# A change to a kernel

A Trainium2 kernel in raw Bass. Each change is traced through the code before it is run; then its result is given, and at the end why.

## The inputs

From the reference program:

~~~python
D_MODEL = 2048
BATCH = 1
SEQ = 128
DEPTH = 1
DEC_BATCH = 1
DEC_SEQ = 256
PAST_LEN = 128
GRID_W = 64
D_MIX = D_MODEL
SSD_WIDTH = D_MIX // 2
SSD_HEAD_DIM = 64
SSD_HEADS = SSD_WIDTH // SSD_HEAD_DIM
SSD_GROUPS = 2
SSD_STATE = 128
SSD_CONV_W = 5
SSD_CHUNK = 128
SSD_CONV_CH = SSD_WIDTH + 2 * SSD_GROUPS * SSD_STATE
RWKV_WIDTH = D_MIX - SSD_WIDTH
RWKV_HEAD_DIM = 64
RWKV_HEADS = RWKV_WIDTH // RWKV_HEAD_DIM
DECAY_LORA = 64
ICLR_LORA = 64
GATE_LORA = 160
N_SSD_IN = 2 * SSD_WIDTH + 2 * SSD_GROUPS * SSD_STATE + 2 * SSD_HEADS
N_RWKV_IN = 3 * RWKV_WIDTH + 2 * DECAY_LORA + ICLR_LORA + GATE_LORA
N_IN = N_SSD_IN + N_RWKV_IN
RWKV_SPLITS = [RWKV_WIDTH, 2 * RWKV_WIDTH, 3 * RWKV_WIDTH, 3 * RWKV_WIDTH + DECAY_LORA,
               3 * RWKV_WIDTH + 2 * DECAY_LORA, 3 * RWKV_WIDTH + 2 * DECAY_LORA + ICLR_LORA]
N_EXPERTS = 16
EC_CAPACITY = 2
EXPERT_FF = 1024
N_MOD = 6
NORM_EPS = 1e-6
GN_EPS = 64e-5
DECAY_SCALE = 0.606531
POS_BASE = 10000.0
~~~

The reference program's inputs, by name, type and shape:

~~~text
x_prompt: float32 [1, 128, 2048]
x_sample: float32 [1, 256, 2048]
state_ssd_fwd: float32 [1, 1, 16, 64, 128]
state_ssd_bwd: float32 [1, 1, 16, 64, 128]
state_rwkv_fwd: float32 [1, 1, 16, 64, 64]
state_rwkv_bwd: float32 [1, 1, 16, 64, 64]
c: float32 [1, 2048]
c_ctx: float32 [2048]
w_ada: float32 [1, 2048, 12288]
b_ada: float32 [1, 12288]
norm_mix_g: float32 [1, 2048]
norm_ffn_g: float32 [1, 2048]
w_in: float32 [1, 2048, 6016]
w_out: float32 [1, 2048, 2048]
ssd_conv_w: float32 [1, 5, 1536]
ssd_conv_b: float32 [1, 1536]
ssd_A_log: float32 [1, 2, 16]
ssd_dt_bias: float32 [1, 2, 16]
ssd_D: float32 [1, 16]
ssd_norm_g: float32 [1, 1024]
rwkv_mu: float32 [1, 3424]
rwkv_w0: float32 [1, 2, 1024]
rwkv_w_up: float32 [1, 2, 64, 1024]
rwkv_a0: float32 [1, 1024]
rwkv_a_up: float32 [1, 64, 1024]
rwkv_g_up: float32 [1, 160, 1024]
rwkv_k_k: float32 [1, 1024]
rwkv_k_a: float32 [1, 1024]
rwkv_r_k: float32 [1, 16, 64]
rwkv_ln_g: float32 [1, 1024]
rwkv_ln_b: float32 [1, 1024]
router_w: float32 [1, 2048, 16]
exp_w_gate: float32 [1, 16, 2048, 1024]
exp_w_up: float32 [1, 16, 2048, 1024]
exp_w_down: float32 [1, 16, 1024, 2048]
final_norm_g: float32 [2048]
~~~

## The kernel

This version passes the check below. Parts that the changes do not touch are left out, as marked.

~~~python
import math
from contextlib import ExitStack
import numpy as np
import concourse.bass as bass
from concourse import mybir
F32 = mybir.dt.float32
F32R = mybir.dt.float32r
ALU = mybir.AluOpType
ACT = mybir.ActivationFunctionType
AX = mybir.AxisListType
P = 128
D = 2048
KC = D // P
LC, LS = 128, 256
T = LC + LS
# ... lines 16 to 27 left out
Q = 64
NCH = T // Q
# ... lines 30 to 36 left out
def constants():
# ... lines 38 to 48 left out
    one = np.ones((P, Q))
    for d in range(2):
        before = (s < u) if d == 0 else (s > u)
        after = (s > u) if d == 0 else (s < u)
        upto = after | (s == u)
        pieces[f"e1_{d}"] = np.concatenate([one, before, before], 1)
        pieces[f"e2_{d}"] = np.concatenate([upto, one, after], 1)
        top = (r < Q)[:, None]
        pieces[f"x_{d}"] = np.concatenate([top | upto, one], 1)
# ... lines 58 to 87 left out
def program(nc, I, O, table, stop="all"):
    ctx = ExitStack()
    sem = {}
    def S(name):
        if name not in sem:
            sem[name] = nc.alloc_semaphore(name)
        return sem[name]
# ... lines 95 to 101 left out
        ps = [ctx.enter_context(nc.psum_tensor(f"bank{n}", [P, 512], F32)) for n in range(8)]
# ... lines 103 to 327 left out
def ssd_shared(nc, I, S, sb, ps, par, modT, gain, xT, C, cond, hT, lora, w_narrow, mixed, w_xz, wa, w_in, B, Cm, Btok, BC, d_cum, d_ea, seg, eac, whole, tokq, cin, acc, sig):
    COLS = [(2048 + n * P, P) for n in range(4)] + [(N_SSD_IN + 3072, P), (N_SSD_IN + 3264, P)]
    with ExitStack() as st:
# ... lines 331 to 356 left out
        def _(sp):
            def load_scalars():
                with nc.allow_non_contiguous_dma(reason="per-head scalars"):
                    for t in range(TILES):
                        rows = slice(t * 2 * HEADS, (t + 1) * 2 * HEADS)
# ... lines 362 to 401 left out
        def _(pe):
            def project(n, done):
                pe.wait_ge(loaded[n], 16)
                for k in range(KC):
# ... lines 406 to 409 left out
                    if (n, k) == (3, 6):
                        pe.wait_ge(S("dt_rows"), 1)
                        for t in range(TILES):
                            rows = slice(t * 2 * HEADS, (t + 1) * 2 * HEADS)
# ... lines 414 to 447 left out
            for k in range(KC):
                rows = slice(32 * (k % 4), 32 * (k % 4) + 32)
                pe.matmul(ps[1][rows, 0:P], shift[:, k], w_narrow[:, k], start=(k < 4), stop=(k >= KC - 4))
            for k in range(KC):
                rows = slice(32 * (k % 4), 32 * (k % 4) + 32)
# ... lines 453 to 496 left out
        def _(act):
# ... lines 498 to 518 left out
            def lora_in(n):
                b = ps[(4, 4, 2)[n]]
                rows = slice(0, LW[n])
# ... lines 522 to 536 left out
            for n in range(4):
# ... lines 538 to 541 left out
                out_of(cin[:, n % 2, 2:130], slice(0, P), ps[BANK[n]], 0, LC, n + 1 if n < 3 else None)
                out_of(cin[:, n % 2, 134:390], slice(0, P), ps[BANK[n]], LC, T, n + 1 if n < 3 else None).then_inc(S("bc_in"), 1)
# ... lines 544 to 557 left out
        def _(dve):
# ... lines 559 to 562 left out
            link(nc.vector.tensor_reduce(back[:, 2:5], of, AX.X, ALU.add))
            link(nc.vector.tensor_reduce(back[:, 0:1], back[:, 2:5], AX.X, ALU.add))
            link(nc.vector.tensor_scalar(back[:, 1:2], back[:, 0:1], -2.0, 1.0, ALU.mult, ALU.add))
            link(nc.vector.tensor_reduce(fold[:], C("ident").rearrange("p (j r) -> p r j", j=4)[:, 0:2, :], AX.X, ALU.add))
# ... lines 567 to 629 left out
            for h in range(2):
                rows = slice(h * HD, (h + 1) * HD)
# ... lines 632 to 841 left out
                if c % 2:
                    dve.wait_ge(S("adah_T"), c // 2 + 1)
                    ada_column(nc, ps[4], par, modT, 2 + c // 2).then_inc(S("adah_col"), 1)
                assert link.n == STEPS
            turns(dve, body)
def ssd_norm(nc, S, ps, par, C, mixed, sq, rstd):
    HG = KC // 4
    def scalar(act):
        for k in range(PAIRS):
            if k >= 2:
                act.wait_ge(S("gn_sum"), k - 1)
            nc.scalar.activation(sq[k % 2][:], mixed[:, k], ACT.Square).then_inc(S("gn_sq"), 1)
        act.wait_ge(S("gn_mean"), 1)
        for g in range(2):
            ins = nc.scalar.sqrt(rstd[g][:], rstd[g][:])
        ins.then_inc(S("gn_root"), 1)
    def tensor(pe):
        for k in range(PAIRS):
            pe.wait_ge(S("gn_sq"), k + 1)
            pe.matmul(ps[k // HG][:, 0:T], C("ones"), sq[k % 2][:], start=(k % HG == 0), stop=(k % HG == HG - 1)).then_inc(S("gn_sum"), 1)
    def vector(dve):
        dve.wait_ge(S("gn_sum"), PAIRS)
        for g in range(2):
            ins = nc.vector.tensor_scalar(rstd[g][:], ps[g][:, 0:T], 1.0 / (HG * P), EPS, ALU.mult, ALU.add)
        ins.then_inc(S("gn_mean"), 1)
        dve.wait_ge(S("gn_root"), 1)
        for g in range(2):
            ins = nc.vector.reciprocal(rstd[g][:], rstd[g][:])
        ins.then_inc(S("gn_rstd"), 1)
        dve.wait_ge(S("gn_rstd"), 1)
        for k in range(PAIRS):
            ins = nc.vector.scalar_tensor_tensor(mixed[:, k], mixed[:, k], par[:, G_SSD + k:G_SSD + k + 1], rstd[k // HG][:], ALU.mult, ALU.mult)
        ins.then_inc(S("gn_done"), 1)
        dve.wait_ge(S("gn_done"), 1)
    return scalar, tensor, vector
TAIL = 3
def tail_weights(rows):
    return [rows[:, n * D + 1024:(n + 1) * D].rearrange("p (k c) -> p k c", c=P) for n in range(TAIL)]
def rwkv(nc, I, O, table, S, sb, ps, cst, par, modT, gain, xT, C, hT, mixed, lora, spare):
    w_in = I["w_in"].rearrange("l (k p) n -> p (l k) n", p=P)
    w_out = I["w_out"].rearrange("l (k p) n -> p (l k) n", p=P)
    w_up = I["rwkv_w_up"].rearrange("l d r n -> (l d r) n")
    a_up, g_up = I["rwkv_a_up"][0], I["rwkv_g_up"][0]
    with ExitStack() as st:
        w = sb(st, "w_rkv", [P, 3, KC // 2, P])
        lw = sb(st, "lw", [P, 3, P])
        raw = sb(st, "raw_rkv", [P, 3, T + 3])
        sh = sb(st, "sh", [P, T + 1])
        mu = sb(st, "mu_rkv", [P, 2, 24])
        omk = sb(st, "omk", [P, PAIRS])
        reset = sb(st, "reset64", [P, T])
        r, k, kk, ka, a, g, rk, bonus, t0, yc, rstd = (sb(st, n, [P, T]) for n in ("r", "k", "kk", "ka", "a", "g", "rk", "bonus", "t0", "yc", "gn_rstd"))
        v = sb(st, "v", [P, Q + T])
        sg = sb(st, "sg", [P, 2, T])
        ex = [sb(st, "ex", [P, 3, T]), spare[:].rearrange("p k c -> p (k c)")[:, 0:3 * T].rearrange("p (j t) -> p j t", j=3)]
        wl = sb(st, "wl", [P, 2 * NCH])
        wls = sb(st, "wls", [Q, 2, 2 * NCH])
        s0 = sb(st, "s0", [P, 2, HD])
        fin = sb(st, "fin_r", [Q, 2, P])
        fo = sb(st, "fo", [P, 2, HD])
        M1 = [sb(st, f"M1_{d}", [P, NCH, 3, Q]) for d in range(2)]
        M2 = [sb(st, f"M2_{d}", [P, NCH, 3, Q]) for d in range(2)]
        W1 = [sb(st, f"W1_{d}", [P, NCH, 3, Q]) for d in range(2)]
        WX = [sb(st, f"WX_{d}", [P, 4 * NCH * Q]) for d in range(2)]
        WI = [sb(st, f"WI_{d}", [P, 3, NCH * Q]) for d in range(2)]
        VS = [sb(st, f"VS_{d}", [P, NCH, 2, HD]) for d in range(2)]
        W2 = [x[:, 0:3 * NCH * Q].rearrange("p (c j q) -> p c j q", c=NCH, j=3) for x in WX]
        P1 = [x[:, 3 * NCH * Q:].rearrange("p (c q) -> p c q", c=NCH) for x in WX]
        XX = [x[:].rearrange("p (h c q) -> p h c q", h=2, c=NCH) for x in WX]
        X, XT, CT = ([x[:, j].rearrange("p (c q) -> p c q", c=NCH) for x in WI] for j in range(3))
        PU = [x[:, 1:3].rearrange("p j q -> p (j q)").rearrange("p (c q) -> p c q", c=NCH) for x in WI]
        w_loaded = [S(f"w_loaded{n}") for n in range(3)]
        w_tail = tail_weights(hT.rearrange("p k t -> p (k t)"))
        norm_scalar, norm_tensor, norm_vector = ssd_norm(nc, S, ps, par, C, mixed, (t0, rk), (yc, rstd))
        block = st.enter_context(nc.Block())
        HP = (slice(0, Q), slice(Q, P))
        XX_PARTS = ((0, 4), (4, NCH))
        XX_BANK = (((2, 0), (1, 5)), ((3, 4), (2, 0)))
        SEQ = (((0, 1), (2, 3, 4, 5)), ((1, 0), (5, 4, 3, 2)))
        states = [I["state_rwkv_fwd"].rearrange("b l h v k -> (b l h v) k"), I["state_rwkv_bwd"].rearrange("b l h v k -> (b l h v) k")]
# ... lines 922 to 927 stand in the diff
                    for part in range(2):
                        seq = SEQ[d][part]
                        if rnd < 2 or part == 1:
                            yield rnd, 2 * d + part, d, seq[rnd], seq[rnd + 1] if rnd + 1 < len(seq) else None
        def feed_bank(i):
            return 3 if i < 6 and i % 2 == 0 else 6
        def out_chunk(p, i):
            return 6 * (p - PAIRS + 2) + i if isinstance(p, int) and p >= PAIRS - 2 else None
        def turns(eng, body):
            for p in range(PAIRS):
                body(p, p > 0, min(PAIRS - 1 - p, 2))
        @block.sync
        def _(sp):
            def load_half(p, m):
                if 6 * p + m >= 5:
                    sp.wait_ge(S("w_used"), 6 * p + (m - 2))
                    sp.sem_inc(S("w_held"), 1)
                j, half = m % 6 // 2, m % 2
                n = out_chunk(p, m - 12) if m >= 12 else None
                if n is None:
                    src = w_in[:, half * (KC // 2):(half + 1) * (KC // 2), bass.ds((p + m // 6) * P + (N_SSD_IN + 1024 * j), P)]
                else:
                    src = w_out[:, 0:KC // 2, n * P:(n + 1) * P]
                sp.dma_start(w[:, m % 3], src).then_inc(w_loaded[m % 3], 16)
            def load_decay(p):
                sp.dma_start(lw[:, 0], w_up[:, bass.ds(p * P + 0, P)]).then_inc(S("lw_loaded"), 16)
                sp.dma_start(lw[0:64, 1], a_up[:, bass.ds(p * P + 0, P)]).then_inc(S("lw_loaded"), 16)
            def load_gate(p):
                sp.dma_start(lw[:, 2], g_up[0:P, bass.ds(p * P + 0, P)]).then_inc(S("lg_loaded"), 16)
                sp.dma_start(lw[64:96, 1], g_up[P:P + 32, bass.ds(p * P + 0, P)]).then_inc(S("lg_loaded"), 16)
            def load_states(p):
                for d in range(2):
                    sp.dma_start(s0[:, d], states[d][bass.ds(p * P + 0, P), :]).then_inc(S("s0_loaded"), 16)
            def store_states(p):
                sp.wait_ge(S("fo_ready"), p + 1)
                for d in range(2):
                    sp.dma_start(finals[d][bass.ds(p * P + 0, P), :], fo[:, d]).then_inc(S("fo_out"), 16)
            def body(p, prev, more):
                for m in range(12, 15):
                    load_half(p, m)
                if more:
                    sp.wait_ge(S("w1_in"), p + 1)
                    load_decay(p + 1)
                    sp.wait_ge(S("s0_in"), p + 1)
                    load_states(p + 1)
                if prev:
                    store_states(p - 1)
                load_half(p, 15)
                if more:
                    sp.wait_ge(S("g_in"), p + 1)
                    load_gate(p + 1)
                load_half(p, 16)
                load_half(p, 17)
            for m in range(2, 5):
                load_half(0, m)
            load_decay(0)
            load_gate(0)
            load_states(0)
            for m in range(5, 12):
                load_half(0, m)
            turns(sp, body)
            for n in range(TAIL):
                sp.dma_start(w_tail[n], w_out[:, KC // 2:KC, n * P:(n + 1) * P]).then_inc(S("tail_loaded"), 16)
            store_states(PAIRS - 1)
            sp.wait_ge(S("fo_out"), 32 * PAIRS)
        @block.gpsimd
        def _(pool):
            ahead(pool, S, "P1_in0", "P1_in1", "XX_ready0", "XX_ready1")
            nc.gpsimd.memset(raw[:], 0.0)
            nc.gpsimd.memset(v[:], 0.0)
            for d in range(2):
                nc.gpsimd.memset(VS[d][:], 0.0)
            nc.gpsimd.memset(reset[:], 1.0).then_inc(S("reset_ones"), 1)
            pool.wait_ge(S("reset_ones"), 1)
            nc.gpsimd.memset(c6(reset[:])[:, :, 0:1], 0.0)
            i2 = C("i2").unsqueeze(1).to_broadcast([P, NCH, Q])
            for d in range(2):
                nc.gpsimd.tensor_copy(M1[d][:, :, 0], i2)
                ins = nc.gpsimd.tensor_copy(M2[d][:, :, 1], i2)
            ins.then_inc(S("rwkv_fixed"), 1)
# ... lines 1008 to 1016 left out
        def _(pe):
# ... lines 1018 to 1061 left out
            def gate(p):
                pe.wait_ge(S("bonus_ready"), p + 1)
                pe.wait_ge(S("lg_loaded"), (p + 1) * 32)
                pe.wait_ge(S("wl_ready"), 2 * p + 2)
                for h in range(2):
                    at = T + h * 2 * NCH
                    pe.matmul(ps[7][0:Q, at:at + 2 * NCH], C("ident")[:, h * Q:(h + 1) * Q], wl[:], start=True, stop=True)
                small(7, lw[:, 2], lora[:, 2], None, stop=False)
                small(7, lw[64:96, 1], lora[64:96, 1], "g_in", start=False)
            def mean(q):
                pe.wait_ge(S("y_read"), q + 1)
                pe.wait_ge(S("sig_out"), 3 * min(q + 2, PAIRS))
                small(7, C("blk"), yc[:], "mean_in")
            def variance(q):
                pe.wait_ge(S("yc_sq"), q + 1)
                small(7, C("blk"), rstd[:], "var_in")
            AHEAD = (2, 4, 8, 11)
            per_level = ((0, 2, 0, 4), (0, 2, 0, 4), (0, 2, 0, 3), (0, 2, 0, 2), (0, 4, 0, 2))
            FED = [AHEAD[3] + sum(sum(per_level, ())[:n]) for n in range(21)]
            ROUND = (40, 42, 45, 48)
            def turn(p):
                pe.wait_ge(S("shifted"), 3 * p + 3)
                pe.wait_ge(S("s0_loaded"), (p + 1) * 32)
                for c in range(NCH):
                    pe.transpose(ps[4 + c // 4][:, c % 4 * P:(c % 4 + 1) * P], v[:, c * Q:c * Q + P], C("ident"))
                for d in range(2):
                    mm = pe.transpose(ps[5][0:HD, (2 + d) * P:(3 + d) * P], s0[:, d], C("ident"))
                mm.then_inc(S("s0_in"), 1)
            def body(p, prev, more):
                def chunk_product(bank, out, lhsT, rhs):
                    return pe.matmul(ps[bank][out], lhsT, rhs, start=True, stop=True)
                pe.wait_ge(S("hats0"), 4 * p + 4)
                hold()
                for c in range(NCH):
                    for h in range(2):
                        mm = chunk_product(c // 2, (HP[h], slice((c % 2) * 192, (c % 2 + 1) * 192)), M2[0][HP[h], c, 2], M1[0][HP[h], c])
                mm.then_inc(S("E1_in0"), 1)
                feed(p, 0, AHEAD[0])
                pe.wait_ge(S("hats1"), 4 * p + 4)
                pe.wait_ge(S("VS_ready"), p + 1)
                if prev:
                    pe.wait_ge(S("fo_ready"), p)
                hold()
                for c in range(NCH):
                    for h in range(2):
                        chunk_product(5, (HP[1 - h], slice(c * Q, (c + 1) * Q)), M2[1][HP[h], c, 2], M1[1][HP[h], c, 2])
                    for h in range(2):
                        mm = chunk_product(3 + c // 3, (HP[h], slice(c % 3 * P, (c % 3 + 1) * P)), M2[1][HP[h], c, 2], M1[1][HP[h], c, 0:2])
                mm.then_inc(S("E1_in1"), 1)
                if prev:
                    mean(p - 1)
                feed(p, AHEAD[0], AHEAD[1])
                for d in range(2):
                    pe.wait_ge(S(f"W1_ready{d}"), 3 * p + 3)
                hold()
                for c in range(NCH):
                    for d in range(2):
                        for h in range(2):
                            mm = chunk_product(3 * d + c // 2, (HP[(h + d) % 2], slice((c % 2) * 192, (c % 2 + 1) * 192)), M1[d][HP[h], c, 2], M2[d][HP[h], c])
                mm.then_inc(S("E2_in"), 1)
                feed(p, AHEAD[1], AHEAD[1] + 2)
                if prev:
                    variance(p - 1)
                feed(p, AHEAD[1] + 2, AHEAD[2])
                for d in range(2):
                    pe.wait_ge(S(f"W2_ready{d}"), 3 * p + 3)
                hold()
                for c in range(NCH):
                    for d in range(2):
                        for h in range(2):
                            mm = chunk_product(3 * d, (HP[(h + 1 + d) % 2], slice(c * Q, (c + 1) * Q)), M1[d][HP[h], c, 2], M2[d][HP[h], c, 2])
                mm.then_inc(S("XT_in"), 1)
                feed(p, AHEAD[2], AHEAD[3] - 1)
                pe.wait_ge(S("rk"), p + 1)
                pe.wait_ge(S("sig_out"), 3 * p + 3)
                if prev:
                    pe.wait_ge(S("var_read"), p)
                small(7, C("blk"), rk[:], "bonus_sum")
                feed(p, AHEAD[3] - 1, AHEAD[3])
                for n in range(1, 6):
# ... lines 1142 to 1147 stand in the diff
                                mm = pe.matmul(ps[3 * d][HP[1 - h], c * Q:(c + 1) * Q], CT[d][HP[h], c], X[d][HP[h], c], start=True, stop=True)
                        mm.then_inc(S(f"P1_in{d}"), 1)
                        feed(p, FED[4 * (n - 1) + d], FED[4 * (n - 1) + d + 1])
                        if d == 1 and n in (3, 4) and more:
# ... lines 1152 to 1164 stand in the diff
                            feed(p, f0, f0 + 2)
                            gate(p)
                            f0 += 2
                        feed(p, f0, f1)
                    if n in (2, 3) and more:
                        front(p + 1, 2 * n - 4)
                for d in range(2):
                    pe.wait_ge(S(f"X_final{d}"), p + 1)
                hold()
                for c in range(NCH):
                    for d in range(2):
                        for h in range(2):
                            at = HP[(h + d) % 2]
                            mm = chunk_product(3 * d + c // 4, (HP[h], slice((c % 4) * P, (c % 4 + 1) * P)), X[d][at, c], W2[d][at, c, 0:2])
                mm.then_inc(S("PU_in"), 1)
                feed(p, FED[20], ROUND[0])
                for d in range(2):
                    pe.wait_ge(S(f"PU_out{d}"), p + 1)
                    hold()
                    for part, (c0, c1) in enumerate(XX_PARTS):
                        if (d, part) == (1, 1):
                            pe.wait_ge(S("XX_ready0"), 4 * p + 2 + 1)
                        for c in range(c0, c1):
                            for first in (True, False):
                                for h in range(2):
                                    out = ps[XX_BANK[d][part][h]][:, (c - c0) * P:(c - c0 + 1) * P]
                                    lhs, rhs = (M1[d][HP[h], c, 0:2], M2[d][HP[h], c, 0:2]) if first else (W1[d][HP[h], c, 0:2], PU[d][HP[h], c])
                                    mm = pe.matmul(out, lhs, rhs, start=first, stop=not first)
                        mm.then_inc(S(f"XX_in{d}"), 1)
                for rnd, item, d, c, nxt in rounds():
                    if (item, d) == (0 if rnd < 2 else 1, 0):
                        if rnd == 0:
                            feed(p, ROUND[0], ROUND[1])
                            pe.wait_ge(S("XX_ready0"), 4 * p + 4 + 1)
                            pe.wait_ge(S("XX_ready1"), 4 * p + 4 + 1)
                            pe.wait_ge(S("VS_ready"), p + 1)
                        else:
                            feed(p, ROUND[rnd], ROUND[rnd + 1])
                            pe.wait_ge(S("state_out"), 10 * p + 4 * rnd)
                    hold()
                    for h in range(2):
                        at = item * P + h * HD
                        mm = pe.matmul(ps[rnd % 2][0:Q, at:at + HD], XX[d][:, h, c, Q:P], VS[d][:, c, h], start=True, stop=True)
                    mm.then_inc(S("state_in"), 1)
                def y_chunks(*chunks):
                    for c in chunks:
                        for h in range(2):
                            for d in range(2):
                                mm = pe.matmul(ps[7][HP[h], c * Q:(c + 1) * Q], VS[d][:, c, h], XX[d][:, h, c, 0:Q], start=(d == 0), stop=(d == 1))
                    return mm
                if more:
                    pe.wait_ge(S("sig_out"), 3 * p + 6)
                y_chunks(0, 1, 3, 4)
                for d in range(2):
                    mm = pe.transpose(ps[3][:, d * HD:(d + 1) * HD], fin[:, d], C("ident", 0, Q)[:, 0:Q])
                mm.then_inc(S("fin_T"), 1)
                if more:
                    turn(p + 1)
                pe.wait_ge(S("state_out"), 10 * p + 10)
                hold()
                y_chunks(2, 5).then_inc(S("y_in_r"), 1)
            for half in range(2):
                pe.sem_inc(S("w_used"), 1)
            norm_tensor(pe)
            feed(-2, KC, 3 * KC)
            for step in range(4):
                front(0, step)
                feed(-1, 8 * step, 8 * step + 8 if step < 3 else 3 * KC)
            turn(0)
            turns(pe, body)
            def tail(n, k0, k1):
                for k in range(k0, k1):
                    pe.matmul(ps[n][:, 0:T], w_tail[n][:, k - KC // 2], mixed[:, k], start=(k == KC // 2), stop=False)
            pe.wait_ge(S("tail_loaded"), 16 * TAIL)
            pe.wait_ge(S("pair_done"), PAIRS - 1)
            tail(0, 8, 10)
            mean(PAIRS - 1)
            tail(0, 10, 13)
            variance(PAIRS - 1)
            tail(0, 13, 15)
# ... lines 1245 to 1247 left out
        def _(act):
# ... lines 1249 to 1283 left out
            def body(p, prev, more):
# ... lines 1285 to 1295 left out
                for n in range(1, 6):
                    if n in (3, 4) and more:
                        front(p + 1, 2 * n - 6)
                    for d in range(2):
                        act.wait_ge(S(f"P1_in{d}"), 5 * p + n + 1)
                        nc.scalar.copy(P1[d], c6(ps[3 * d][:, 0:T])).then_inc(S(f"P1_out{d}"), 1)
# ... lines 1302 to 1341 left out
        def _(dve):
# ... lines 1343 to 1360 left out
                    link = Link(dve, S("key_dve"), 2 * q)
                    dve.wait_ge(S("sig_out"), 3 * q + 1)
                    link(V.tensor_scalar(ka[:], a[:], col(K_A), omk[:, bass.ds(q, 1)], ALU.mult, ALU.add))
                    link(V.tensor_tensor(k[:], k[:], ka[:], ALU.mult))
                if step == 4:
                    link = Link(dve, S("unit_dve"), 3 * q)
                    dve.wait_ge(S("kk_root"), q + 1)
                    link(V.tensor_scalar(t0[:], t0[:], 1e-12, None, ALU.max))
                    link(V.reciprocal(t0[:], t0[:]))
                    link(V.tensor_tensor(kk[:], kk[:], t0[:], ALU.mult))
                if step == 5:
                    V.scalar_tensor_tensor(rk[:], r[:], col(R_K), k[:], ALU.mult, ALU.mult).then_inc(S("rk"), 1)
                    V.tensor_tensor(ka[:], kk[:], a[:], ALU.mult).then_inc(S("ka"), 1)
                if step >= 6:
                    dve.wait_ge(S("sig_out"), 3 * q + step - 4)
                    cumulate(q, step - 6)
            def cumulate(q, d):
                back = slice(None, None, -1) if d else slice(None)
                x = ex[d]
                V.tensor_tensor_scan(x[:, 1][:, back], reset[:], sg[:, d][:, back], 0.0, ALU.mult, ALU.add).then_inc(S("scanned"), 1)
                dve.wait_ge(S("scanned"), 2 * q + d + 1)
                V.tensor_tensor(x[:, 2], x[:, 1], sg[:, d], ALU.subtract).then_inc(S("cum_done"), 1)
            def hats(p, d):
                dve.wait_ge(S("ex_ready"), 2 * p + d + 1)
                if d == 0:
                    dve.wait_ge(S("ka"), p + 1)
                end = 0 if d else Q - 1
                V.tensor_copy(wl[:, d * NCH:(d + 1) * NCH].unsqueeze(2), c6(ex[d][:, 0])[:, :, end:end + 1]).then_inc(S("wl_ready"), 1)
                for out, x, y in ((M2[d][:, :, 2], kk, 2), (M1[d][:, :, 1], k, 1), (M1[d][:, :, 2], ka, 1), (M2[d][:, :, 0], r, 0)):
                    V.tensor_tensor(out, c6(x[:]), c6(ex[d][:, y]), ALU.mult).then_inc(S(f"hats{d}"), 1)
                dve.wait_ge(S(f"hats{d}"), 4 * p + 4)
            def y_read(q):
                dve.wait_ge(S("y_in_r"), q + 1)
                V.tensor_copy(yc[:], ps[7][:, 0:T]).then_inc(S("y_read"), 1)
            def centre(q):
                dve.wait_ge(S("y_read"), q + 1)
                dve.wait_ge(S("mean_in"), q + 1)
                V.scalar_tensor_tensor(yc[:], ps[7][:, 0:T], -1.0 / HD, yc[:], ALU.mult, ALU.add).then_inc(S("yc"), 1)
            def var_read(q):
                dve.wait_ge(S("var_in"), q + 1)
                V.tensor_scalar(rstd[:], ps[7][:, 0:T], 1.0 / HD, GN_EPS, ALU.mult, ALU.add).then_inc(S("var_read"), 1)
            def end(q):
                link = Link(dve, S("end_dve"), 4 * q)
                dve.wait_ge(S("var_root"), q + 1)
                link(V.reciprocal(rstd[:], rstd[:]))
                link(V.tensor_tensor(yc[:], yc[:], rstd[:], ALU.mult))
                link(V.tensor_scalar(yc[:], yc[:], par[:, bass.ds(q + LN_G, 1)], par[:, bass.ds(q + LN_B, 1)], ALU.mult, ALU.add))
                link(V.tensor_tensor(yc[:], yc[:], bonus[:], ALU.add))
                V.tensor_tensor(mixed[:, bass.ds(q + PAIRS, 1)].rearrange("p a t -> p (a t)"), yc[:], g[:], ALU.mult).then_inc(S("pair_done"), 1)
            FRONT = {(1, 0): (0,), (2, 0): (1,), (2, 1): (2,), (3, 1): (3,), (4, 0): (6,), (4, 1): (4,), (5, 0): (5,), (5, 1): (7,)}
            def add_part(p, i):
                n = out_chunk(p, i)
                if n is None:
                    return
                dve.wait_ge(S("w_used"), 6 * p + 13 + i)
                for ctx, c0, c1 in ((1, 0, LC), (0, LC, T)):
                    ins = V.scalar_tensor_tensor(xT[:, n, c0:c1], ps[6][:, c0:c1], modT[:, 2 * KC + n, ctx:ctx + 1], xT[:, n, c0:c1], ALU.mult, ALU.add)
                ins.then_inc(S("out_part"), 1)
            def body(p, prev, more):
                if prev:
                    y_read(p - 1)
                link = Link(dve, S("X_dve"), 4 * p)
                i2 = C("i2").unsqueeze(1).to_broadcast([P, NCH, Q])
                def masked(n, d, dst, mask):
                    dve.wait_ge(S(f"E1_in{d}" if n == 1 else "E2_in"), p + 1)
                    for b in range(3):
                        if (n, d) == (1, 1):
                            c, j = (slice(0, NCH), slice(2, 3)) if b == 2 else (slice(3 * b, 3 * b + 3), slice(0, 2))
                            cols = (j.stop - j.start) * Q
                            V.tensor_tensor(dst[:, c, j], ps[3 + b][:, 0:384].rearrange("p (c j q) -> p c j q", j=j.stop - j.start, q=Q),
                                            C(mask)[:, j.start * Q:j.stop * Q].rearrange("p (j q) -> p j q", q=Q).unsqueeze(1).to_broadcast([P, 384 // cols, j.stop - j.start, Q]), ALU.mult).then_inc(S("W1_ready1"), 1)
                            continue
                        V.tensor_tensor(dst[:, 2 * b:2 * b + 2].rearrange("p c j q -> p c (j q)"), ps[3 * d + b][:, 0:384].rearrange("p (c q) -> p c q", c=2),
                                        C(mask).unsqueeze(1).to_broadcast([P, 2, 3 * Q]), ALU.mult).then_inc(S(f"W{n}_ready{d}"), 1)
                def identity_minus(out, Ab, mask):
                    link(V.tensor_tensor(out, Ab, C(mask).unsqueeze(1).to_broadcast([P, NCH, Q]), ALU.mult))
                    return V.tensor_tensor(out, i2, out, ALU.subtract)
                for d in range(2):
                    masked(1, d, W1[d], f"e1_{d}")
                if prev:
# ... lines 1441 to 1465 stand in the diff
                            if prev:
                                end(p - 1)
                                dve.wait_ge(S("pair_done"), p)
                            dve.wait_ge(S("bonus_sum"), p + 1)
                            V.tensor_tensor(bonus[:], ps[7][:, 0:T], v[:, Q:Q + T], ALU.mult).then_inc(S("bonus_ready"), 1)
                            dve.wait_ge(S("bonus_ready"), p + 1)
                        if more:
                            for step in FRONT.get((n, d), ()):
                                front(p + 1, step)
                for d in range(2):
                    for part, (c0, c1) in enumerate(XX_PARTS):
                        dve.wait_ge(S(f"XX_in{d}"), 2 * p + part + 1)
                        for h in range(2):
                            src = ps[XX_BANK[d][part][h]][:, 0:(c1 - c0) * P].rearrange("p (c q) -> p c q", q=P)
                            V.tensor_tensor(XX[d][:, h, c0:c1], src, C(f"x_{d}").unsqueeze(1).to_broadcast([P, c1 - c0, P]), ALU.mult).then_inc(S(f"XX_ready{d}"), 1)
                dve.wait_ge(S("g_out"), p + 1)
                for n, (rnd, item, d, c, nxt) in enumerate(rounds()):
                    dve.wait_ge(S("state_in"), 10 * p + (4, 8, 10)[rnd])
                    src = ps[rnd % 2][0:Q, item * P:(item + 1) * P].rearrange("p (h v) -> p h v", h=2)
                    dst = (fin[:, d] if nxt is None else VS[d][0:Q, nxt].rearrange("p h v -> p (h v)")).rearrange("p (h v) -> p h v", h=2)
                    V.tensor_tensor(dst, src, wls[:, :, d * NCH + c:d * NCH + c + 1].to_broadcast([Q, 2, HD]), ALU.mult).then_inc(S("state_out"), 1)
                    if more and n in (3, 7):
                        hats(p + 1, n // 4)
                add_part(p, 5)
            norm_vector(dve)
            link = Link(dve, S("rwkv_dve"))
            link(V.tensor_scalar(mu[:, 0], par[:, MU:MU + 24], -1.0, 1.0, ALU.mult, ALU.add))
            link(V.tensor_scalar(mu[:, 1], par[:, MU:MU + 24], 0.5, None, ALU.mult))
            link(V.tensor_scalar(omk[:], par[:, K_A:K_A + PAIRS], -1.0, 1.0, ALU.mult, ALU.add))
            for step in (0, 1, 2, 3, 6, 4, 5, 7):
                front(0, step)
            for d in range(2):
                hats(0, d)
            turns(dve, body)
            y_read(PAIRS - 1)
            centre(PAIRS - 1)
            var_read(PAIRS - 1)
            end(PAIRS - 1)
EARLY = 5
def early_slots(w_early, cst):
    at = CONST["blk"][0]
    return [w_early[:, n] for n in range(EARLY - 1)] + [cst[:, at:at + 2048]]
def expert_rows(I):
    wide = [I[n].rearrange("l e (q p c) n -> p (l e q) (c n)", p=P, c=2) for n in ("exp_w_gate", "exp_w_up")]
    tall = I["exp_w_down"].rearrange("l e (q p) n -> p (l e q) n", p=P)
    halves = I["exp_w_down"].rearrange("l e (q c p) n -> p (l e q) c n", p=P, c=2)
    def block(e, n):
        if e == N_EXP - 1 and n >= 16:
            half = (n - 16) // 4
            return halves[:, e * 4 + n % 4, :, half * 1024:(half + 1) * 1024]
        return wide[n % 2][:, e * 8 + n // 2] if n < 16 else tall[:, e * 8 + n - 16]
    return block
def project_out(nc, I, O, table, S, sb, ps, cst, par, modT, gain, xT, C, mixed, paired, gates, gfin, w_early, acc, sums, shifts, xtok):
    RING, BANKS = 4, 3
    w_out = I["w_out"].rearrange("l (k p) n -> p (l k) n", p=P)
    ROUTER = ((1, 0), (0, 32))
    with ExitStack() as st:
        w = sb(st, "w_out_ring", [P, RING, KC, P])
        rw = sb(st, "rw", [P, KC, N_EXP])
        rwg = sb(st, "rwg", [P, KC, 48])
        rws = sb(st, "rws", [P, KC, 48])
        sq = sb(st, "sq_out", [P, 2, T])
        gcol = sb(st, "gcol", [P, KC, 64])
        col = sb(st, "shift_col", [48, 2])
        diag = sb(st, "shift_diag", [48, 48])
        loaded = [S(f"out_loaded{n}") for n in range(RING)]
        block = st.enter_context(nc.Block())
        w_tail = tail_weights(xtok.rearrange("p t d -> p (t d)"))
        def first(n):
            return KC - 1 if n < TAIL else 0 if n >= 12 else KC // 2
        @block.sync
        def _(sp):
            for n in range(TAIL, KC):
                if n >= RING + TAIL:
                    sp.wait_ge(S("out_in"), n - RING + 1)
                sp.dma_start(w[:, n % RING, first(n):KC], w_out[:, first(n):KC, n * P:(n + 1) * P]).then_inc(loaded[n % RING], 16)
                if n == TAIL:
                    sp.dma_start(rw[:], I["router_w"].rearrange("l (k p) n -> p (l k) n", p=P)).then_inc(S("rw_loaded"), 16)
                if n == RING:
                    sp.dma_start(gfin[:], I["final_norm_g"].unsqueeze(0).to_broadcast([P, D])).then_inc(S("gfin_loaded"), 16)
# ... lines 1546 to 1653 left out
def experts(nc, I, O, table, S, sb, ps, cst, par, modT, gain, xT, C, arena, paired, gates, gfin, w_early, acc, sums, shifts, xtok):
# ... lines 1655 to 1660 left out
    with ExitStack() as st:
# ... lines 1662 to 1687 left out
        def in_work(t):
            return (slice(0, N_EXP), slice(0, LC)) if t == 0 else (slice(32, 32 + N_EXP), slice((t - 1) * P, t * P))
        COLS = (slice(0, 64), slice(64, P))
# ... lines 1691 to 1713 left out
        def _(pe):
# ... lines 1715 to 1752 left out
            def scatter(e, i):
# ... lines 1754 to 1765 left out
                for h in range(2):
                    rows = slice(64 * h, 64 * h + SLOTS)
# ... lines 1768 to 1847 left out
        def _(act):
            one = C("ones", 0, 1)[:, 0:1]
            nc.scalar.sqrt(tiny[:, 0:1], one)
            act.wait_ge(S("mean_f"), 1)
            nc.scalar.sqrt(rstd[:], rstd[:]).then_inc(S("root_f"), 1)
            nc.scalar.activation(tiny[:, 1:2], one, ACT.Exp)
# ... lines 1854 to 1874 left out
            nc.scalar.sqrt(tiny[:, 2:3], one)
# ... lines 1876 to 1910 left out
        def _(dve):
# ... lines 1912 to 1921 left out
            link(V.tensor_reduce(mx[:], aff[:], AX.X, ALU.max))
            V.tensor_tensor(aff[:], aff[:], mx[:].unsqueeze(2).to_broadcast([P, TILES, N_EXP]), ALU.subtract).then_inc(S("shift_max"), 1)
            dve.wait_ge(S("aff_exp"), 1)
            link(V.tensor_reduce(mx[:], aff[:], AX.X, ALU.add))
# ... lines 1926 to 1931 left out
            for rnd in range(CAPS // 8):
                rows = slice(0 if rnd < CAPC // 8 else 32, 48)
# ... lines 1934 to 1990 left out
            def mean(t):
                dve.wait_ge(S("y_sq"), 8 + 2 * t)
                link(V.tensor_reduce(rfin[:, t:t + 1], ssq[:, t], AX.X, ALU.add))
# ... lines 1994 to 2028 left out
    I, O = {}, {}
    for name in INS:
        arrays[name] = np.ascontiguousarray(inputs[name])
        I[name] = nc.dram_tensor(name, arrays[name].shape, F32, kind="ExternalInput").ap()
# ... lines 2033 to 2038 left out
~~~

## The check

Each version is built for the chip and then run in the instruction-level simulator with its race detector on. The run must end, and the outputs must be finite and agree with the reference within bounds. A version can fail by a data race, a semaphore race, a deadlock, NaN or inf, wrong values, a read of memory that it has not written, or a refusal by the build. The simulator fills memory that was never written with NaN and refuses most reads of bytes that still belong to an earlier tile.

## Change 1, to the kernel above

~~~diff
--- before.py
+++ after.py
@@ -922,6 +922,8 @@
         finals = [O["rwkv_fwd"].rearrange("b l h v k -> (b l h v) k"), O["rwkv_bwd"].rearrange("b l h v k -> (b l h v) k")]
         def c6(x):
             return x.rearrange("p (c q) -> p c q", c=NCH)
+        def side(x, n, s):
+            return x.rearrange("p c (m two b) -> p c m two b", two=2, b=1 << n)[:, :, :, s]
         def rounds():
             for rnd in range(3):
                 for d in range(2):
@@ -1142,6 +1144,8 @@
                     for d in range(2):
                         pe.wait_ge(S(f"CT_ready{d}"), 5 * p + n)
                         pe.wait_ge(S(f"X_ready{d}"), 5 * p + n)
+                        if n == 1:
+                            pe.wait_ge(S(f"XT_ready{d}"), 5 * p + 1)
                         hold()
                         for c in range(NCH):
                             for h in range(2):
@@ -1152,13 +1156,15 @@
                             front(p + 1, 2 * n - 5)
                     for d in range(2):
                         pe.wait_ge(S(f"P1_out{d}"), 5 * p + n)
+                        pe.wait_ge(S(f"XT_ready{d}"), 5 * p + n)
                         hold()
                         for c in range(NCH):
                             for h in range(2):
                                 o = HP[1 - h]
-                                mm = pe.matmul(ps[3 * d + 1][HP[h], c * Q:(c + 1) * Q], XT[d][o, c], P1[d][o, c], start=True, stop=True)
+                                one = slice(c, c + 1)
+                                mm = pe.matmul(side(c6(ps[3 * d + 1][:, 0:T])[HP[h], one], n, d)[:, 0], XT[d][o, c], side(P1[d][o, one], n, d)[:, 0], start=True, stop=True)
                                 if n < 5:
-                                    mm = pe.matmul(ps[3 * d + 2][o, c * Q:(c + 1) * Q], P1[d][o, c], XT[d][o, c], start=True, stop=True)
+                                    mm = pe.matmul(side(c6(ps[3 * d + 2][:, 0:T])[o, one], n, 1 - d)[:, 0], P1[d][o, c], side(XT[d][o, one], n, 1 - d)[:, 0], start=True, stop=True)
                         mm.then_inc(S(f"D_in{d}"), 1)
                         f0, f1 = FED[4 * (n - 1) + 2 + d], FED[4 * (n - 1) + 3 + d]
                         if (n, d) == (2, 1):
@@ -1441,25 +1447,26 @@
                     centre(p - 1)
                 for d in range(2):
                     dve.wait_ge(S(f"W1_ready{d}"), 3 * p + 3)
-                    identity_minus(X[d], W1[d][:, :, 2], ("low0", "high0")[d])
+                    identity_minus(X[d], W1[d][:, :, 2], ("low0", "high0")[d]).then_inc(S(f"X_ready{d}"), 1)
                 for d in range(2):
                     masked(2, d, W2[d], f"e2_{d}")
                 if prev:
                     var_read(p - 1)
                 for d in range(2):
                     dve.wait_ge(S("XT_in"), p + 1)
-                    identity_minus(XT[d], c6(ps[3 * d][:, 0:T]), ("high0", "low0")[d]).then_inc(S(f"X_ready{d}"), 1)
+                    identity_minus(XT[d], c6(ps[3 * d][:, 0:T]), ("high0", "low0")[d]).then_inc(S(f"XT_ready{d}"), 1)
                     if d == 0:
                         add_part(p, 0)
                 for n in range(1, 6):
                     for d in range(2):
                         dve.wait_ge(S(f"D_in{d}"), 5 * p + n)
                         dve.wait_ge(S(f"X_ready{d}"), 5 * p + n)
-                        ins = V.tensor_tensor(X[d], X[d], c6(ps[3 * d + 1][:, 0:T]), ALU.subtract)
+                        dve.wait_ge(S(f"XT_ready{d}"), 5 * p + n)
+                        x = side(X[d], n, d).rearrange("p c m b -> p (c m) b")
+                        V.tensor_tensor(x, x, side(c6(ps[3 * d + 1][:, 0:T]), n, d).rearrange("p c m b -> p (c m) b"), ALU.subtract).then_inc(S(f"X_ready{d}" if n < 5 else f"X_final{d}"), 1)
                         if n < 5:
-                            V.tensor_tensor(XT[d], XT[d], c6(ps[3 * d + 2][:, 0:T]), ALU.subtract).then_inc(S(f"X_ready{d}"), 1)
-                        else:
-                            ins.then_inc(S(f"X_final{d}"), 1)
+                            x = side(XT[d], n, 1 - d).rearrange("p c m b -> p (c m) b")
+                            V.tensor_tensor(x, x, side(c6(ps[3 * d + 2][:, 0:T]), n, 1 - d).rearrange("p c m b -> p (c m) b"), ALU.subtract).then_inc(S(f"XT_ready{d}"), 1)
                         if d == 1 and n != 3:
                             add_part(p, (1, 2, None, 3, 4)[n - 1])
                         if (n, d) == (1, 1):
~~~

### Trace

1. Hunks in order.
 - Hunk 1 adds `side(x, n, s)`: it splits the 64 columns of a chunk into (m, two, b) with b = 2^n and keeps half s.
 - Hunk 2, PE: at n == 1 there is a new wait on `XT_ready{d}` >= 5p+1 before the P1 product into bank 3d.
 - Hunk 3, PE: a new wait `XT_ready{d}` >= 5p+n. The products into banks 3d+1 and 3d+2 now cover only half the columns, side d and side 1-d.
 - Hunk 4, DVE: level 0 of X increments `X_ready{d}`, and level 0 of XT increments the new `XT_ready{d}`. In levels 1 to 5 the X subtraction works on side d and increments `X_ready` (n<5) or `X_final` (n=5). The XT subtraction works on side 1-d and increments `XT_ready`.

2. Shapes. For n=1, b=2 and m=16; for n=3, b=8 and m=4; for n=5, b=32 and m=1. `side(P1[d][o, one], n, d)[:, 0]` is [64, m, b], 32 columns at every level. The output `side(c6(ps[3 * d + 1][:, 0:T])[HP[h], one], n, d)[:, 0]` is also [64, m, b]. K is 64 partitions `o` for both `XT[d][o, c]` and the moving operand, so contraction agrees. The output starts at partition 0 or 64, as before. One bank holds it all: T = 384 columns, below 512.

3. DVE views. `side(X[d], n, d).rearrange("p c m b -> p (c m) b")` must merge c (step 64) with m (step 2b, count 64/2b). The product is always 64, so the merge is uniform: 96 groups of 2 at n=1, 24 groups of 8 at n=3, 6 groups of 32 at n=5. The PSUM view has the same steps. One input is SBUF and one PSUM, and the output repeats the first input's addresses exactly. The Trainium skill allows one PSUM tensor input to a VectorE instruction, so the operands are legal.

4. Is the correct half kept? E1 has kk rows and ka columns, and `e1_0` masks with `before` while `e2_0` masks the transposed product with `after`. Forward X (d=0) therefore takes "low0": rows later than columns. The level-n correction of a lower block-triangular inverse sits in rows of half 1 and columns of half 0. P1 = CT.T @ X is C X, with columns of half 0; XT.T @ P1 = X C X keeps those columns. That is side 0 = d. The second product, P1.T @ XT, is the transpose, whose columns are half 1 = 1-d. For d=1 the matrix is upper and both flip. The signs of the subtraction are unchanged.

5. Could the dropped half have been nonzero before? It is zero if C holds only the coupling block of its level. The fill of CT is in lines left out. The printed structure points that way: level 0 uses "low0"/"high0", CT is handed over anew per level (`CT_ready` at 5p+n), and six levels double 1 to 64. No further conclusion is drawn from the unseen fill.

6. Stale PSUM columns. Matmuls at level n leave the other 32 columns of each chunk holding older data. The DVE reads `side(c6(ps[3 * d + 1]...), n, d)` and `side(c6(ps[3 * d + 2]...), n, 1 - d)`, exactly the written halves. Each product is start=True, stop=True and nothing accumulates across them, so clearing written bits elsewhere in the bank costs nothing. The unwritten half of X stays valid in SBUF from the level before.

7. Counts. Per p, `X_ready{d}` receives one increment at level 0 and four at n=1..4, five in all. `XT_ready{d}` likewise receives five. For p=0: n=1 needs 1, available after level 0; n=3 needs 3, after level 2; n=5 needs 5, after level 4. For p=7, n=5 needs 40 = 8*5. `X_final` receives one per p. No wait asks for an increment its own pass issues later. Printed waits on `X_ready` are only on PE and DVE; any in left-out lines cannot be checked, but the total per pass is the same as before.

8. Does the earlier `X_ready` break bank 3d at n=1? `identity_minus(XT[d], c6(ps[3 * d][:, 0:T]), ...)` reads bank 3d in its first instruction, and P1 at n=1 overwrites that bank. `X_ready` at level 0 no longer covers this read, since it now fires before XT_in. The added `if n == 1: pe.wait_ge(S(f"XT_ready{d}"), 5 * p + 1)` does: its increment sits on the subtraction after the link. At n=2 and later the reader of bank 3d is the ScalarE copy, covered by `P1_out{d}` >= 5p+n-1 in the preceding half-level.

9. Bank 3d+1 and bank 3d+2 at level n. The former was last read by the X subtraction of level n-1, which posts `X_ready` = 5p+n; PE waited that value at the start of the level. The latter was last read by the XT subtraction, which posts `XT_ready` = 5p+n; PE waits it directly before the products. At n=1 the last readers are the W2 masks, covered by the `W2_ready{d}` waits. While DVE still reads bank 3d+2 at level n-1, PE may already write bank 3d and ScalarE read it: different banks, no collision.

10. SBUF hazards. DVE overwrites X at level n while PE might read it for P1 of level n. `D_in{d}` is on a later matmul, and the Trainium skill says matmuls complete in program order, so that read is over. XT is read by the first product and, in its half, by the second; both precede or carry `D_in`. P1 is rewritten by ScalarE only after the next `P1_in`, later than the D products. On DVE itself, the X and XT of the previous level are covered by the two waits at 5p+n before the in-place subtraction; DVE order alone does not make a read-after-write safe.

11. Is level 5 followed safely? The PU products write banks 0, 1, 3 and 4 after `X_final`, which covers the read of bank 3d+1. XX later uses banks 2 and 5; their last reader, XT at n=4, posted `XT_ready` = 5p+5, which PE passed at n=5. PU overlays XT and CT, and the last XT reads are level-5 matmuls ahead of `PU_in`. In the next pass X is rewritten as before, behind `W1_ready`.

12. Deadlock? PE at n=1 needs XT level 0, which needs `XT_in`, issued earlier by PE. For d=1, DVE first does `add_part(p, 0)`; the former `X_ready1` also stood behind that call. In levels, DVE posts `XT_ready{d}` before `add_part` and `front` of the same turn, where the old `X_ready` stood. So no PE wait now sits behind more DVE work than before. The loop is not closed.

13. Resources. Two semaphore names are added, `XT_ready0` and `XT_ready1`. The chip has 256; the total in use lies partly in left-out lines and cannot be formed. No buffer grows.

14. Weighing. Riskiest is the write of bank 3d at n=1 after `X_ready` was advanced, and the n == 1 `XT_ready` wait closes it. Next are the half-column choices, which agree with the triangle of each direction. What remains is the unseen CT fill and the semaphore total. The forecast is a pass.

Verdict before the run: it passes the check (chance of passing: 87 in 100).

### Result

The version passed the check. It also gave the right result on a Trainium2 chip.

## Why change 1 passed

A near version failed with a data race:

~~~text
PsumBankConflict: PSUM bank conflict (core 0): DVE READ(bank0) and the earlier PE WRITE(bank0) both use PSUM bank 0, partitions 0-31, and nothing orders them: the earlier instruction is PE instruction #1331 and engine DVE is only synchronized with PE instructions through #1323.
Prior Instruction I-3914 :  PE Matmult out=[dt.float32@bank0_set+64:[[512, 64], [1, 64]]] in=[dt.float32@WI_0_set+73792:[[1152, 64], [1, 64]], dt.float32@WI_0_set+74560:[[1152, 64], [1, 64]]] start_tensor_calc=True stop_tensor_calc=True tile_size=(64, 64) tile_position=(64, 0) 
[cut]
~~~

From that version to this one:

~~~diff
--- before.py
+++ after.py
@@ -1145,4 +1145,6 @@
                         pe.wait_ge(S(f"CT_ready{d}"), 5 * p + n)
                         pe.wait_ge(S(f"X_ready{d}"), 5 * p + n)
+                        if n == 1:
+                            pe.wait_ge(S(f"XT_ready{d}"), 5 * p + 1)
                         hold()
                         for c in range(NCH):
~~~

The change splits one handover in two. `X_ready{d}` now rises after level 0 of X, before `identity_minus(XT[d], c6(ps[3 * d][:, 0:T]), ...)` reads bank 3d. At n = 1 the P1 product writes that same bank, and without more, `X_ready{d}` and `CT_ready{d}` would let PE overwrite it first.

The near version lacked only `if n == 1: pe.wait_ge(S(f"XT_ready{d}"), 5 * p + 1)`. In its message, PE instruction #1331 writes bank 0 from `WI_0` at 73792 and 74560. With rows of 1152 elements these are partition 64, columns 64 and 832: chunk 1 of X and of CT. So the write is the P1 product for d = 0. The DVE reader is not named in the printed part; it is the mask multiply that opens `identity_minus(XT[d], ...)` at level 0, the only DVE read of bank 0 that the added wait newly orders; the subtraction after it reads SBUF alone. DVE had synchronized with PE only through #1323.

`XT_ready{d}` is posted after that read, so the wait orders the write behind it. From n = 2 the bank's reader is the ScalarE copy, covered by `P1_out{d}`. Before the change, `X_ready{d}` itself was posted after the XT subtraction and gave this protection.

The deciding rule is in the message: two engines on one PSUM bank and the same partitions must be ordered. The PSUM page of the Trainium skill says the same.

The trace in hindsight. Step 8 decided it: it saw that `X_ready` "no longer covers this read" and closed the gap with the n == 1 wait, the very line the near version lacked. No step that bears on the verdict is found false; in step 13 the 256 semaphores are per NeuronCore, not per chip. Recounted, the five increments per pass, the 40 at p = 7 and the groups 96, 24 and 6 hold. Steps 4 and 5 rested on left-out lines: the masks and the filling of CT. The right result in the check and on the chip settles that dropping the other half is sound for the values. Step 13 left the semaphore total open; the build accepted it.

To carry over. When one semaphore that covered two results is split so that the first can be posted earlier, list each PSUM bank whose reuse relied on the old, later increment, and find the new wait that orders its last read before the next write.
